# A change to a kernel

A Trainium2 kernel in raw Bass. Each change is traced through the code before it is run; then its result is given, and at the end why.

## The inputs

From the reference program:

~~~python
D_MODEL = 1024
BATCH = 1
SEQ = 1024
DEPTH = 2
GRID_W = 64
CTX_LEN = 256
HEAD_DIM = 64
BLOCK = 128
EPS = 1e-6
ROPE_BASE = 10000.0
DIFF_HEADS = 4
DIFF_V = 2 * HEAD_DIM
SWA_Q_HEADS = 8
SWA_KV_HEADS = 2
SWA_GROUP = SWA_Q_HEADS // SWA_KV_HEADS
WINDOW = 128
MLA_HEADS = 8
MLA_Q_LORA = 512
MLA_KV_LORA = 256
MLA_NOPE = 64
MLA_ROPE = 32
MLA_QK = MLA_NOPE + MLA_ROPE
MLA_V = 64
NA_HEADS = 8
NA_ROWS_MAX = 8
NA_COLS = 16
D_FF = 4 * D_MODEL
N_EVEN = (DEPTH + 1) // 2
N_ODD = DEPTH // 2
EVEN_SPLITS = (DIFF_HEADS * 2 * HEAD_DIM, DIFF_HEADS * 2 * HEAD_DIM, DIFF_HEADS * DIFF_V,
               SWA_Q_HEADS * HEAD_DIM, SWA_KV_HEADS * HEAD_DIM, SWA_KV_HEADS * HEAD_DIM)
ODD_SPLITS = (MLA_Q_LORA, MLA_KV_LORA, MLA_ROPE,
              NA_HEADS * HEAD_DIM, NA_HEADS * HEAD_DIM, NA_HEADS * HEAD_DIM)
EVEN_IN = sum(EVEN_SPLITS)
ODD_IN = sum(ODD_SPLITS)
MIX_OUT = DIFF_HEADS * DIFF_V + SWA_Q_HEADS * HEAD_DIM
kernel_name = 'hybrid_diffusion_prefix_trunk'
~~~

The reference program's inputs, by name, type and shape:

~~~text
x: float32 [1, 1024, 1024]
c: float32 [1, 1024]
ctx: float32 [1, 256, 1024]
c_ctx: float32 [1024]
ada_w: float32 [2, 1024, 6144]
ada_b: float32 [2, 6144]
norm1_g: float32 [2, 1024]
norm2_g: float32 [2, 1024]
w_out: float32 [2, 1024, 1024]
mlp_w1: float32 [2, 1024, 4096]
mlp_w2: float32 [2, 4096, 1024]
ev_w_in: float32 [1, 1024, 2304]
diff_q_g: float32 [1, 64]
diff_k_g: float32 [1, 64]
diff_lam: float32 [1, 4, 64]
diff_subln_g: float32 [1, 128]
swa_q_g: float32 [1, 64]
swa_k_g: float32 [1, 64]
swa_sink: float32 [1, 8]
od_w_in: float32 [1, 1024, 2336]
mla_qa_g: float32 [1, 512]
mla_kva_g: float32 [1, 256]
mla_wq_up: float32 [1, 512, 768]
mla_wkv_up: float32 [1, 256, 1024]
mla_q_g: float32 [1, 96]
mla_k_g: float32 [1, 96]
na_q_g: float32 [1, 64]
na_k_g: float32 [1, 64]
na_rpb: float32 [1, 8, 15, 31]
~~~

## The kernel

This version passes the check below. Parts that the changes do not touch are left out, as marked.

~~~python
from collections import namedtuple
from contextlib import ExitStack, contextmanager
import math
import numpy as np
import concourse.bass as bass
from concourse import mybir
ALU = mybir.AluOpType
ACT = mybir.ActivationFunctionType
AX = mybir.AxisListType
F32 = mybir.dt.float32
F32R = mybir.dt.float32r
P = 128
D_MODEL = 1024
KT = D_MODEL // P
SEQ = 1024
CTX = 256
TOK = SEQ + CTX
NT = TOK // P
LT = SEQ // P
GRID_W = 64
HD = 64
EPS = 1e-6
MASKED = -2.0 ** 100
DIFF_HEADS = 4
LAM_INIT = 0.8 - 0.6 * math.exp(0.0)
# ... lines 26 to 31 stand in the diff
RPB_R, RPB_C = 2 * NA_ROWS - 1, 2 * NA_COLS - 1
PADW = 2 * GRID_W - 1
def f32(ap):
    return ap.bitcast(F32)
class Phases:
    def __init__(self, nc):
        self.nc, self.before = nc, None
    @contextmanager
    def phase(self, name, sems):
        st = ExitStack()
        s = namedtuple("Semaphores", sems)(*[st.enter_context(self.nc.semaphore(f"{name}_{n}")) for n in sems.split()])
        yield s
        if self.before is not None:
            self.before[0].close()
        self.before = (st, s)
    def clear_before(self, sp):
        if self.before is not None:
            for sem in self.before[1]:
                sp.sem_clear(sem)
    def end(self):
        with self.nc.Block() as block:
            @block.sync
            def _(sp):
# ... lines 55 to 60 left out
def shape_constants():
    out = {}
    def rope(rot):
        t = np.arange(SEQ, dtype=np.int32)
        row, col = (t // GRID_W).astype(np.float32), (t % GRID_W).astype(np.float32)
# ... lines 66 to 73 left out
        both = np.stack([cos, sin]).astype(np.float32)
# ... lines 75 to 79 left out
    before, after = np.where(c >= q, 0, MASKED), np.where(c <= q, 0, MASKED)
# ... lines 81 to 86 left out
    out["cmaskT"] = np.tile(col.T, (2, 2))
    first, last = np.zeros((2, P, P), np.float32)
# ... lines 89 to 93 left out
class Core:
    def __init__(self, nc, st, ins, out):
        self.nc, self.ins, self.out = nc, ins, out
        self.phases = Phases(nc)
        def sb(name, shape, dt=F32):
            return st.enter_context(nc.sbuf_tensor(name, shape, dt))
# ... lines 100 to 104 left out
        self.ones = sb("ones_sb", [P, P])
        self.identr = sb("identr_sb", [P, P], F32R)
        self.onesr = sb("onesr_sb", [P, P], F32R)
        self.eps = sb("eps_sb", [P, 1])
        self.ps = st.enter_context(nc.psum_tensor("ps", [P, 8, 512], F32))
# ... lines 110 to 121 left out
        self.bias = dram("rpb_bias", [GRID_W, NA_HEADS * RPB_R, GRID_W])
        self.biasT = dram("rpb_biasT", [GRID_W, RPB_R + 1, NA_HEADS, GRID_W])
def opening(k):
# ... lines 125 to 127 left out
    with k.phases.phase("open", names) as s, ExitStack() as st:
        def sb(name, shape, dt=F32):
            return st.enter_context(nc.sbuf_tensor(name, shape, dt))
        HALF = D_MODEL // 2
        HF = HALF // P
        N_HALVES = 6 * D_MODEL // HALF
        XB, WB = 4, 3
        rows = sb("rows", [48, P])
# ... lines 136 to 147 left out
        TB, CB, AB = 0, 4, 6
# ... lines 149 to 153 left out
        with nc.Block() as block:
            @block.sync
            def _(sp):
# ... lines 157 to 174 left out
            def _(pe):
# ... lines 176 to 221 left out
            def _(act):
# ... lines 223 to 254 left out
            def _(dve):
# ... lines 256 to 284 left out
                def modulation(n):
                    j, f0 = n // 2, (n % 2) * HF
                    dve.wait_ge(s.colT, n + 1)
                    part = k.ps[:, CB + n % 2, 0:2 * HF].rearrange("p (f a) -> p f a", a=2)
# ... lines 289 to 320 left out
def project(k, name, layer, w_in, col0, n_cols, units, keeps_h, sums_at=None):
# ... lines 322 to 334 left out
    RAW, LAG, MB, TB = 6, 2, 4, 4
    v_width = max(u.v for u in units)
# ... lines 337 to 341 left out
    with k.phases.phase(name, names) as s, ExitStack() as st:
        def sb(nm, shape, dt=F32):
            return st.enter_context(nc.sbuf_tensor(f"{name}_{nm}", shape, dt))
        wh, wl = sb("wh", [P, KT, n_cols], F32R), sb("wl", [P, KT, n_cols], F32R)
        raw = sb("wraw", [P, RAW, 512])
# ... lines 347 to 363 left out
        with nc.Block() as block:
            @block.sync
            def _(sp):
# ... lines 367 to 415 left out
            def _(pe):
# ... lines 417 to 454 left out
            def _(act):
                def modulate(t, tiles):
# ... lines 457 to 459 left out
                    for f in tiles:
                        a = nc.scalar.activation(h[:, f], h[:, f], ACT.Identity, scale=k.mods[:, layer, 1, f, w:w + 1],
                                                 bias=k.mods[:, layer, 0, f, w:w + 1])
# ... lines 463 to 489 left out
                def values(n):
                    u, x = units[jobs[n][1]], nth_value[n]
                    act.wait_ge(s.mm, n + 1)
                    if x >= 2:
                        act.wait_ge(vd[x % 2], 16 * (x // 2))
                    nc.scalar.copy(vst[:, x % 2, 0:u.v], k.ps[:, n % MB, u.heads * HD:u.heads * HD + u.v]).then_inc(s.vc, 1)
# ... lines 496 to 529 left out
            def _(dve):
# ... lines 531 to 539 left out
                def low_part(n):
                    H, x = units[jobs[n][1]].heads, nth_head[n]
                    dve.wait_ge(s.hi, x + 1)
                    nc.vector.tensor_tensor(qh[:, x % 2, 0:H, 1], y[:, x % 2, 0:H * HD].rearrange("p (h d) -> p h d", d=HD),
                                            f32(qh[:, x % 2, 0:H, 0]), ALU.subtract).then_inc(s.lo, 1)
# ... lines 545 to 607 left out
            def _(pool):
# ... lines 609 to 643 left out
        self.heads_gain, self.gain_scale, self.base, self.values = heads_gain, gain_scale, base, values
        self.width, self.up = rank + extra, w_up.shape[1]
def project_low_rank(k, name, layer, w_in, q, kv):
    nc = k.nc
    H, D, R = MLA_HEADS, MLA_QK, MLA_ROPE
# ... lines 649 to 656 left out
    RT = [x.rank // P for x in ranks]
# ... lines 658 to 660 left out
    RAW, LAG = 3, 2
    IB, LB, UB, TB = (0, 7), 1, 3, 5
    names = ("gains scaled ropec hl0 hl1 wr0 wr1 wr2 whi wlo mm sql rl rli low ah alo at atc up kr kq kb ka ku kc rk kx vc "
             "sqd red y root ri yn w u yf hi lo tr tc qd0 qd1 qd2 qd3 vd")
    with k.phases.phase(name, names) as s, ExitStack() as st:
        def sb(nm, shape, dt=F32):
            return st.enter_context(nc.sbuf_tensor(f"{name}_{nm}", shape, dt))
# ... lines 668 to 671 left out
        raw = sb("raw", [P, RAW, 1024])
# ... lines 673 to 695 left out
        with nc.Block() as block:
            @block.sync
            def _(sp):
# ... lines 699 to 742 left out
            def _(pe):
# ... lines 744 to 807 left out
            def _(act):
# ... lines 809 to 833 left out
                def stage_low(n):
# ... lines 835 to 837 left out
                    rt = RT[jobs[n][1]]
# ... lines 839 to 852 left out
                def roots(n):
                    act.wait_ge(s.red, n + 1)
                    bias = k.eps[:]
                    if n in nth_value:
                        v = nth_value[n]
                        act.wait_ge(s.kb, v + 1)
                        bias = kbias[:, v % 2:v % 2 + 1]
# ... lines 860 to 895 left out
            def _(dve):
                def cut(x):
                    r, f, up = slices[x]
                    dve.wait_ge(s.whi, x + 1)
                    hi, lo = (uh[r][:, f], ul[r][:, f]) if up else (wh[r][:, f], wl[r][:, f])
# ... lines 901 to 916 left out
                def low_part(n):
                    dve.wait_ge(s.hi, n + 1)
                    nc.vector.tensor_tensor(qh[:, n % 2, :, 1], y[:], f32(qh[:, n % 2, :, 0]), ALU.subtract).then_inc(s.lo, 1)
                def heads(n):
                    (t, r), me = jobs[n], n + 1
                    values = n in nth_value
# ... lines 923 to 929 left out
                    dve.wait_ge(s.ri, me)
                    nc.vector.tensor_tensor(y[:, :, 0:w], src, rs[:].unsqueeze(2).broadcast_to([P, H, w]), ALU.mult).then_inc(s.y, 1)
# ... lines 932 to 947 left out
                    for b in range(2):
                        nc.vector.tensor_tensor(v5(u_[:])[:, :, :, b], v5(rot)[:, :, :, 1 - b],
                                                sin[:, :, :, b].broadcast_to([P, H, 2, R // 4]), ALU.mult).then_inc(s.u, 1)
                    dve.wait_ge(s.u, 2 * x + 2)
                    nc.vector.tensor_tensor(rot, rot, rope[:, 0, t].unsqueeze(1).broadcast_to([P, H, R]), ALU.mult).then_inc(s.w, 1)
                    dve.wait_ge(s.w, x + 1)
                    nc.vector.tensor_tensor(rot, rot, u_[:], ALU.add).then_inc(s.yf, 1)
# ... lines 955 to 971 left out
            def _(pool):
# ... lines 973 to 975 left out
                for n in value_jobs:
# ... lines 977 to 979 left out
                    if v:
                        pool.wait_ge(s.rk, v)
                    nc.gpsimd.tensor_tensor(a, kr[:, v % 2], gain[1][:, MLA_NOPE:D], ALU.mult).then_inc(s.ka, 1)
                    pool.wait_ge(s.ka, v + 1)
                    for b in range(2):
                        nc.gpsimd.tensor_tensor(v4(u)[:, :, b], v4(a)[:, :, 1 - b], v4(rope[:, 1, t])[:, :, b], ALU.mult).then_inc(s.ku, 1)
                    pool.wait_ge(s.ku, 2 * v + 2)
                    nc.gpsimd.tensor_tensor(a, a, rope[:, 0, t], ALU.mult).then_inc(s.kc, 1)
                    pool.wait_ge(s.kc, v + 1)
                    if v:
                        pool.wait_ge(s.kx, v)
                    nc.gpsimd.tensor_tensor(done, a, u, ALU.add).then_inc(s.rk, 1)
class BiasSpread:
    NAMES = "zero rows rowsR wide wideR turned bias"
    HR = NA_HEADS * RPB_R
    def __init__(self, k, rpb):
        self.k, self.rpb = k, rpb
    def tiles(self, sb):
        self.rows, self.rowsR = sb("pad_rows", [self.HR, PADW + 1]), sb("pad_rowsR", [self.HR, PADW + 1])
        self.wide = sb("pad_wide", [self.HR, GRID_W * (PADW + 1)])
# ... lines 1000 to 1017 stand in the diff
        sp.dma_start(self.rows[:, mid:mid + RPB_C], self.rpb.rearrange("h r c -> (h r) c")).then_inc(s.rows, 16)
        for r in range(RPB_R):
            at = (RPB_R - 1 - r) * NA_HEADS
            sp.dma_start(self.rowsR[at:at + NA_HEADS, mid:mid + RPB_C], self.rpb[:, r]).then_inc(s.rowsR, 16)
        sp.wait_ge(s.wide, 1)
        sp.dma_start(self.k.bias.rearrange("c r k -> r c k"), self.falling()).then_inc(s.bias, 16)
    def last_store(self, s, sp):
        sp.wait_ge(s.turned, 1)
        sp.dma_start(self.k.biasT[:, 0:RPB_R].rearrange("k r h c -> (r h) k c"), self.turned[:]).then_inc(s.bias, 16)
class Piece:
    def __init__(self, q, runs, masks=(), bias=None):
        self.q, self.masks, self.bias = q, masks, bias
        self.tiles, self.mm, col = [], [], 0
        for key, n in runs:
            for c in range(0, n, P):
                self.tiles.append(((key + c) // P, min(P, n - c)))
            while n:
                m = min(n, 512 - col % 512)
                if self.mm and self.mm[-1][0] + self.mm[-1][2] == col and self.mm[-1][1] + self.mm[-1][2] == key and col % 512:
                    self.mm[-1] = (self.mm[-1][0], self.mm[-1][1], self.mm[-1][2] + m)
                else:
                    self.mm.append((col, key, m))
                col, key, n = col + m, key + m, n - m
        self.width = col
def window_pieces():
    out = []
    for q in range(LT):
        lo, hi = max(0, q - 1), min(LT, q + 2)
        masks = ([(0, CTX)] if q > 0 else []) + ([(1, CTX + (q + 1 - lo) * P)] if q < LT - 1 else [])
        out.append(Piece(q, [(SEQ, CTX), (lo * P, (hi - lo) * P)], masks=masks))
    return out + [Piece(q, [(SEQ, CTX)]) for q in range(LT, NT)]
def neighbour_pieces():
    out = []
    for q in range(LT):
        rows = [min(max(r - NA_ROWS // 2, 0), 2 * LT - NA_ROWS) for r in (2 * q, 2 * q + 1)]
        n = rows[1] - rows[0] + NA_ROWS
        n += n % 2
        out.append(Piece(q, [(SEQ, CTX), (rows[0] * GRID_W, n * GRID_W)],
                         bias=(rows[0] - 2 * q + NA_ROWS - 1, n, rows[1] > rows[0])))
# ... lines 1057 to 1063 left out
class Step:
    def __init__(self, block, key, q, n, first, last):
        self.block, self.key, self.q, self.n, self.first, self.last = block, key, q, n, first, last
def steps_of_head(pieces):
    seen = [[t for t, _ in u.tiles] for u in pieces]
    out, blocks = [], []
    for b, q0 in enumerate(range(0, len(pieces), 4)):
        tiles = range(q0, min(q0 + 4, len(pieces)))
        blocks.append((q0, len(tiles)))
        for key in [LT] + list(range(LT)) + list(range(LT + 1, NT)):
            qs = [q for q in tiles if key in seen[q]]
            if qs:
                assert qs == list(range(qs[0], qs[-1] + 1))
                out.append(Step(b, key, qs[0], len(qs), key == LT, key == NT - 1))
    return out, blocks
def attend(k, name, pieces, heads, load_head, parts, v_width, mix, mix_col, sink=None, bias=None, beside=None):
    nc = k.nc
    NQ = len(pieces)
    PAIRS = heads // 2
    BANK = 512
# ... lines 1084 to 1095 stand in the diff
    place = [V] * NU
# ... lines 1097 to 1120 stand in the diff
        top, rowsum = sb("top", [P, 2]), sb("ls", [P, 4])
        o_sb = sb("o", [P, 2, NQ, v_width])
        if sink is not None:
            sinkm, esink = sb("sinkm", [P, BLOCKS, 4]), sb("es", [P, BLOCKS, 4])
            wmask, wband = sb("wm", [P, 2, P], F32R), sb("wb", [P, 3, P], F32R)
            sinks = sb("sinks", [P, heads])
        if bias is not None:
            BR, ND = 2 * NA_ROWS - 2, NA_ROWS - 1
            raw, rawT = sb("br", [P, 2, BR, GRID_W]), sb("brT", [P, 2, ND, P])
            b_sb, bT = sb("b", [P, 2, BR, GRID_W], F32R), sb("bT", [P, 2, 2, ND, P], F32R)
            cmask, cmaskT = sb("cm", [P, GRID_W]), sb("cmT", [P, P])
            rmask = sb("rm", [P, 4, P], F32R)
        mtab = sb("mtab", [P, 5, P]) if sink is not None or bias is not None else None
        tables = 3 if sink is not None or bias is not None else 0
        if beside is not None:
            beside.tiles(sb)
        def rough_scores():
            return k.ps[:, 0:RB].rearrange("p b c -> p (b c)")
        def scores(x):
            return k.ps[:, RB + x % SB]
        def nth(i, x):
            return i * V + x + 1
        def unit_nth(i, u):
            return i * NU + u + 1
        def block_nth(i, b):
            return i * BLOCKS + b + 1
# ... lines 1147 to 1160 left out
        def added(p, t):
            out = []
            if t.key < LT and sink is not None:
                e = t.q - t.key + 1
                out.append((t.q, t.n, wband[:, e:e + t.n].rearrange("p e q -> p (e q)")))
            if t.key < LT and bias is not None:
                e = t.q - t.key + ND // 2
                for part in range(2):
                    out.append((t.q, t.n, bT[:, p, part, e:e + t.n].rearrange("p e q -> p (e q)")))
                for q in range(t.q, t.q + t.n):
                    if pieces[q].bias[2] and abs(t.key - q) == 2:
                        out.append((q, 1, rmask[:, 2 if t.key < q else 3]))
            return out
        with nc.Block() as block:
            @block.sync
            def _(sp):
                k.phases.clear_before(sp)
                if sink is not None:
                    sp.dma_start(mtab[:, 0:2], k.ins["wmask"]).then_inc(s.tab, 16)
                    sp.dma_start(mtab[:, 2:5], k.ins["wband"]).then_inc(s.tab, 16)
                    sp.dma_start(sinks[:], sink.unsqueeze(0).broadcast_to([P, heads])).then_inc(s.tab, 16)
                if bias is not None:
                    sp.dma_start(cmask[:], k.ins["cmask"]).then_inc(s.tab, 16)
                    sp.dma_start(cmaskT[:], k.ins["cmaskT"]).then_inc(s.tab, 16)
                    sp.dma_start(mtab[:, 0:4], k.ins["rmask"]).then_inc(s.tab, 16)
                def fetch(i, p, free):
                    if bias is not None:
                        if free:
                            wait_then_store(sp, s.bp, (i - 1) * 2 + p + 1, s.mk)
# ... lines 1190 to 1196 stand in the diff
                        fetch(0, 1, False)
                        if beside is not None:
                            beside.loads(s, sp)
                    for p in range(2):
                        if not last:
                            fetch(i + 1, p, True)
                        wait_then_store(sp, s.o, i * BLOCKS + (p + 1) * NB, s.mk)
                        dst = mix.rearrange("(t p) d -> p t d", p=P)[:, 0:NQ, bass.ds((i * 2 + p) * v_width + mix_col, v_width)]
                        sp.dma_start(dst, o_sb[:, p]).then_inc(s.st0 if p == 0 else s.st1, 16)
                    if first and beside is not None:
                        beside.last_store(s, sp)
                walk(sp, PAIRS, pair)
                if beside is not None:
                    sp.wait_ge(s.bias, 32)
                sp.wait_ge(s.st0, 16 * PAIRS)
                sp.wait_ge(s.st1, 16 * PAIRS)
            @block.tensor
# ... lines 1214 to 1219 stand in the diff
                    if u % NQ == 0:
                        pe.wait_ge(s.ld0 if p == 0 else s.ld1, i * 16 * loads + 16 * loads)
                        if bias is not None:
                            pe.wait_ge(s.bp, i * 2 + p + 1)
                    if free:
# ... lines 1225 to 1262 stand in the diff
                        pe.wait_ge(s.o, block_nth(i, b - 1))
                    for j in range(head_blocks[b % NB][1]):
                        mm = pe.transpose(k.ps[:, TB, j * P:j * P + v_width + 1], oT_sb[:, b % 2, j * P:(j + 1) * P],
                                          k.ident[0:v_width + 1, 0:v_width + 1])
                    mm.then_inc(s.oT, 1)
                def pair(i, first, last):
                    for x in range(V):
                        if first and x == 0:
# ... lines 1271 to 1292 stand in the diff
                    nc.scalar.activation(esink[:, b, 0:n], sinkm[:, b, 0:n], ACT.Exp).then_inc(s.es, 1)
                def exps(i, x, first):
                    t = head_steps[x % NS]
# ... lines 1296 to 1302 stand in the diff
                        act.wait_ge(s.oT, block_nth(i, b - 2))
                    n = head_blocks[b % NB][1] * P
                    nc.scalar.copy(oT_sb[:, b % 2, 0:n], k.ps[0:v_width + 1, OB, 0:n]).then_inc(s.ocp, 1)
                def pair(i, first, last):
# ... lines 1307 to 1322 stand in the diff
                    nc.vector.tensor_copy(wmask[:], mtab[:, 0:2]).then_inc(s.rt, 1)
# ... lines 1324 to 1345 stand in the diff
                        nc.vector.tensor_reduce(top[:, u % 2:u % 2 + 1], here, AX.X, ALU.max).then_inc(s.top, 1)
                        dve.wait_ge(s.top, unit_nth(i, u))
                        nc.vector.tensor_scalar(m, top[:, u % 2:u % 2 + 1], sinks[:, bass.ds(i * 2 + p, 1)], -1.0,
                                                ALU.max, ALU.mult).then_inc(s.nm, 1)
                        dve.wait_ge(s.nm, unit_nth(i, u))
                    else:
# ... lines 1352 to 1358 stand in the diff
                        if not first:
                            dve.wait_ge(s.es, block_nth(i - 1, b))
                        nc.vector.tensor_scalar(sinkm[:, b, 0:n], f32(negmax[:, b, 0:n]), sinks[:, bass.ds(i * 2 + p, 1)], None,
                                                ALU.add).then_inc(s.sm, 1)
                def result(i, b, first):
                    p, (q0, n) = b // NB, head_blocks[b % NB]
                    me = block_nth(i, b)
                    turned = k.ps[:, TB].rearrange("p (j c) -> p j c", c=P)[:, 0:n]
                    dve.wait_ge(s.oT, me)
                    total = turned[:, :, v_width]
                    if sink is not None:
                        dve.wait_ge(s.es, me)
                        nc.vector.tensor_tensor(rowsum[:, 0:n], total, esink[:, b, 0:n], ALU.add).then_inc(s.ls, 1)
                        dve.wait_ge(s.ls, me)
                        total = rowsum[:, 0:n]
                    nc.vector.reciprocal(rowsum[:, 0:n], total).then_inc(s.ri, 1)
                    dve.wait_ge(s.ri, me)
                    if not first and b % NB == 0:
# ... lines 1377 to 1396 stand in the diff
                if beside is not None:
                    beside.on_gpsimd(s, pool)
def stacked_loader(qk, q_base, k_index, v_dram, v_index, v_width, n_q):
# ... lines 1400 to 1423 stand in the diff
    def load(sp, i, p, place, placeT, sem):
        first_row = (i * 2 + p) * RPB_R + 1
        for q in range(2):
            sp.dma_start(place[q * GRID_W:(q + 1) * GRID_W],
                         k.bias[:, bass.ds(first_row - q, 2 * NA_ROWS - 2)]).then_inc(sem, 16)
            for key in range(2):
                first = 1 + q - key
                rows = k.biasT[:, first:first + 2 * NA_ROWS - 2].rearrange("k (d two) h c -> k d two h c", two=2)[:, :, 0]
                sp.dma_start(placeT[key * GRID_W:(key + 1) * GRID_W, :, q * GRID_W:(q + 1) * GRID_W],
                             rows[:, :, bass.ds(i * 2 + p, 1)].squeeze(2)).then_inc(sem, 16)
    return load
def attend_diff(k, name, ins):
    nc = k.nc
    pieces = [Piece(q, [(0, TOK)]) for q in range(LT)] + [Piece(q, [(SEQ, CTX)]) for q in range(LT, NT)]
    NQ, V, PAIRS, DV = NT, 2 * NT, DIFF_HEADS // 2, 2 * HD
    names = "ld0 ld1 lam lp lr le l1 nl S mx ex r1 c mix T ev pv r0 o st0 st1"
    with k.phases.phase(name, names) as s, ExitStack() as st:
        def sb(nm, shape, dt=F32):
            return st.enter_context(nc.sbuf_tensor(f"{name}_{nm}", shape, dt))
        q_sb = sb("q", [P, 2, 2, TOK], F32R)
        k_sb = sb("k", [P, 2, 2, 2, TOK], F32R)
        v_sb = sb("v", [P, 2, NT, DV])
        e_sb = sb("e", [P, 3, 2, TOK])
        pt_sb = sb("pt", [P, 2, NT, P])
        negmax = sb("nm", [P, 2, 2])
        rowsum = sb("ls", [P, 4, 2])
        r1, coef, r0 = sb("r1", [P, 2]), sb("c", [P, 2]), sb("r0", [P, 2])
        o_sb = sb("o", [P, 2, NQ, DV])
        lam4, lprod, lsum, nlam = sb("lam4", [P, 4, HD]), sb("lprod", [P, 2, HD]), sb("lsum", [P, 2]), sb("nlam", [P, 1])
        TB, OB = 6, 7
        def scores(b):
            return k.ps[:, 3 * b:3 * b + 3].rearrange("p b c -> p (b c)")
        def nth(i, v):
            return i * V + v + 1
# ... lines 1458 to 1468 left out
        with nc.Block() as block:
            @block.sync
            def _(sp):
                k.phases.clear_before(sp)
                sp.dma_start(lam4[:], ins["diff_lam"][0].unsqueeze(0).broadcast_to([P, 4, HD])).then_inc(s.lam, 16)
                def fetch(i, p):
                    sem = s.ld0 if p == 0 else s.ld1
                    hd = i * 2 + p
                    for m in range(2):
                        sp.dma_start(f32(q_sb[:, p, m]), k.qkA[hd * 2 + m]).then_inc(sem, 16)
                        for part in range(2):
                            for half in range(2):
                                sp.dma_start(f32(k_sb[half * HD:(half + 1) * HD, p, m, part]),
                                             k.qkA[8 + hd * 2 + m, part * HD:(part + 1) * HD]).then_inc(sem, 16)
                    sp.dma_start(v_sb[:, p], k.vA.rearrange("(t p) d -> p t d", p=P)[:, :, hd * DV:(hd + 1) * DV]).then_inc(sem, 16)
                fetch(0, 0)
                fetch(0, 1)
                for i in range(PAIRS):
                    for p in range(2):
                        sp.wait_ge(s.o, i * V + (p + 1) * NQ)
# ... lines 1489 to 1491 left out
                        sp.dma_start(dst, o_sb[:, p]).then_inc(s.st0 if p == 0 else s.st1, 16)
# ... lines 1493 to 1495 left out
            def _(pe):
# ... lines 1497 to 1517 left out
                def values(i, v, c):
                    u = pieces[v % NQ]
                    nt = len(u.tiles)
                    pe.wait_ge(s.ev, turn_nth(i, v, c))
                    if c == 0 and (i or v):
                        pe.wait_ge(s.o, nth(i, v - 1))
                    for x in range(4 * c, min(4 * c + 4, nt)):
                        mm = pe.matmul(k.ps[:, OB, 0:DV], pt_sb[:, v % 2, x], v_sb[:, v // NQ, u.tiles[x][0]],
                                       start=(x == 0), stop=(x == nt - 1))
                    if c == turns(v) - 1:
                        mm.then_inc(s.pv, 1)
# ... lines 1529 to 1544 left out
            def _(act):
# ... lines 1546 to 1556 left out
                def evacuate(i, v, c):
# ... lines 1558 to 1560 left out
                    lo, hi = 4 * c, min(4 * c + 4, len(pieces[v % NQ].tiles))
# ... lines 1562 to 1577 left out
            def _(dve):
# ... lines 1579 to 1633 left out
def layer_end(k, name, layer, n_tok, parts, w_out, w1, w2, subln=None, following=None):
# ... lines 1635 to 1637 left out
    SB = len(chunks)
    C, F, U = FF // FFC, FFC // P, FFC // P + KT
    NP, NU = len(parts), len(parts) * KT
# ... lines 1641 to 1643 left out
    AB = A_COLS // P
    RB = 4
# ... lines 1646 to 1658 left out
    with k.phases.phase(name, names) as s, ExitStack() as st:
        def sb(nm, shape, dt=F32):
            return st.enter_context(nc.sbuf_tensor(f"{name}_{nm}", shape, dt))
# ... lines 1662 to 1664 left out
        rows = nc.alloc_sbuf_tensor_at(f"{name}_rows", [P, RB, D_MODEL], F32, offset=at)
        plain = nc.alloc_sbuf_tensor_at(f"{name}_plain", [P, F, n_tok], F32, offset=at + F * n_tok * 4)
        assert at + 2 * F * n_tok * 4 == nc.sbuf_base and RB * D_MODEL <= F * n_tok
        raw = sb("raw", [P, 2, KT, P])
# ... lines 1669 to 1679 left out
        top = at - 2 * KT * n_tok * 4
# ... lines 1681 to 1689 left out
        def nth(c, e):
            return NU + c * U + e + 1
        def x_nth(c, n):
            return NU + c * KT + n + 1
        def places(e):
# ... lines 1695 to 1697 left out
        def turned(t):
# ... lines 1699 to 1701 left out
        with nc.Block() as block:
            @block.sync
            def _(sp):
# ... lines 1705 to 1749 left out
            def _(pe):
# ... lines 1751 to 1865 left out
            def _(act):
# ... lines 1867 to 1892 left out
                def modulate(p, f):
# ... lines 1894 to 1896 left out
                    nc.scalar.activation(here, here, ACT.Identity, scale=k.mods[:, layer, 4, f, m:m + 1],
                                         bias=k.mods[:, layer, 3, f, m:m + 1]).then_inc(s.fm, 1)
                    act.wait_ge(s.fm, p * KT + f + 1)
                    nc.scalar.copy(hh[:, f, c0:c0 + w], here).then_inc(s.hh, 1)
                def cut(c, e, first):
                    wh, _, nf = places(e)
# ... lines 1903 to 1968 left out
            def _(dve):
# ... lines 1970 to 2013 left out
                def split(p, f):
# ... lines 2015 to 2088 left out
                def modulation_part(c, f, first):
# ... lines 2090 to 2096 left out
                    for w in range(2):
                        if f == 0:
                            part = nc.vector.tensor_scalar(a_acc[:, w], a_raw, k.sil2[:, f, w:w + 1], None, ALU.mult)
# ... lines 2100 to 2176 left out
~~~

## The check

Each version is built for the chip and then run in the instruction-level simulator with its race detector on. The run must end, and the outputs must be finite and agree with the reference within bounds. A version can fail by a data race, a semaphore race, a deadlock, NaN or inf, wrong values, a read of memory that it has not written, or a refusal by the build. The simulator fills memory that was never written with NaN and refuses most reads of bytes that still belong to an earlier tile.

## Change 1, to the kernel above

~~~diff
--- before.py
+++ after.py
@@ -26,6 +26,7 @@
 FF = 4 * D_MODEL
 FFC = 512
 NEXT_BANK = 5
+SLICE = 4
 MLA_HEADS, MLA_QK, MLA_NOPE, MLA_ROPE, MLA_V = 8, 96, 64, 32, 64
 MLA_QL, MLA_KVL = 512, 256
 NA_HEADS, NA_COLS, NA_ROWS = 8, 16, 8
@@ -1000,18 +1001,22 @@
         self.turned = sb("pad_turned", [self.HR, GRID_W, GRID_W])
     def falling(self):
         return self.wide[:, GRID_W - 1:GRID_W - 1 + GRID_W * PADW].rearrange("r (c j) -> r c j", c=GRID_W)[:, :, :GRID_W]
+    def in_slices(self, copy):
+        for c in range(0, GRID_W, SLICE):
+            last = copy(slice(c, c + SLICE))
+        return last
     def on_gpsimd(self, s, pool):
         nc = self.k.nc
         copies = self.wide[:].rearrange("r (c j) -> r c j", c=GRID_W)
         nc.gpsimd.memset(self.rows[:], 0.0).then_inc(s.zero, 1)
         nc.gpsimd.memset(self.rowsR[:], 0.0).then_inc(s.zero, 1)
         pool.wait_ge(s.rows, 16)
-        nc.gpsimd.tensor_copy(copies, self.rows[:].unsqueeze(1).to_broadcast([self.HR, GRID_W, PADW + 1])).then_inc(s.wide, 1)
+        self.in_slices(lambda c: nc.gpsimd.tensor_copy(copies[:, c], self.rows[:].unsqueeze(1).to_broadcast([self.HR, SLICE, PADW + 1]))).then_inc(s.wide, 1)
         pool.wait_ge(s.rowsR, 16 * RPB_R)
         pool.wait_ge(s.bias, 16)
-        nc.gpsimd.tensor_copy(copies, self.rowsR[:].unsqueeze(1).to_broadcast([self.HR, GRID_W, PADW + 1])).then_inc(s.wideR, 1)
+        self.in_slices(lambda c: nc.gpsimd.tensor_copy(copies[:, c], self.rowsR[:].unsqueeze(1).to_broadcast([self.HR, SLICE, PADW + 1]))).then_inc(s.wideR, 1)
         pool.wait_ge(s.wideR, 1)
-        nc.gpsimd.tensor_copy(self.turned[:], self.falling().rearrange("r c j -> r j c")).then_inc(s.turned, 1)
+        self.in_slices(lambda c: nc.gpsimd.tensor_copy(self.turned[:, :, c], self.falling()[:, c].rearrange("r c j -> r j c"))).then_inc(s.turned, 1)
     def loads(self, s, sp):
         sp.wait_ge(s.zero, 2)
         mid = (PADW - RPB_C) // 2
@@ -1084,12 +1089,13 @@
     head_steps, head_blocks = steps_of_head(pieces)
     NS, NB = len(head_steps), len(head_blocks)
     V, NU, BLOCKS = 2 * NS, 2 * NQ, 2 * NB
-    PT = 4
+    split = parts == "three"
+    PT, LAG = 4, 3 if split else 2
     assert V % PT == 0
     wide = max(p.width for p in pieces)
     RB = -(-wide // BANK)
-    SB = 2 if RB == 3 else 4
-    OB, TB = 6, 7
+    SB = 5 - RB
+    EB, OB, TB = 5, 6, 7
     loads = load_head(None, None, None, None, None, None)
     last_step = [max(x for x in range(V) if (x // NS) * NB + head_steps[x % NS].block == b) for b in range(BLOCKS)]
     first_step = [0] + [x + 1 for x in last_step[:-1]]
@@ -1097,24 +1103,36 @@
     for u in 2 * list(reversed(range(NU))):
         b = (u // NQ) * NB + u % NQ // 4
         following = place[u + 1] if u + 1 < NU else place[0] + V
-        place[u] = min(first_step[b] - 2, following - max(1, NS // NQ))
+        place[u] = min(first_step[b] - 3, following - max(1, NS // NQ))
     def maxima_at(x):
         return [(n, u) for n in range(2) for u in range(NU) if place[u] + n * V == x]
+    def extremes_at(x):
+        return [(n, b) for n in range(2) for b in range(BLOCKS) if first_step[b] - 1 + n * V == x]
+    def biases_at(x):
+        return [(n, p, y) for n in range(2) for p in range(2) for y in range(4) if place[p * NQ] - 8 + y + n * V == x]
     def blocks_at(x, later):
         return [(n, b) for n in range(2) for b in range(BLOCKS) if last_step[b] + later == x + n * V]
     def after(later):
         return [b for b in range(BLOCKS) if last_step[b] + later >= V]
-    names = "ld0 ld1 st0 st1 tab rt vone R top nm sm dg S ex pv ocp oT es ls ri o mk bl0 bl1 bh bp"
+    names = "ld0 ld1 st0 st1 tab rt vone kone vh vl R top nm sm dg xp row S pf ex lo pv ocp oT es ls ri o mk bl0 bl1 bh bp"
     if beside is not None:
         names += " " + beside.NAMES
     with k.phases.phase(name, names) as s, ExitStack() as st:
         def sb(nm, shape, dt=F32):
             return st.enter_context(nc.sbuf_tensor(f"{name}_{nm}", shape, dt))
-        rows = MLA_QK if parts == "three" else P
-        q_sb = sb("q", [rows, 2, 2 if parts == "three" else 1, TOK], F32R)
-        k_sb = sb("k", [rows, 2, 2, TOK], F32R)
+        D = MLA_QK if split else HD
+        if split:
+            q_sb, k_sb = sb("q", [D + 1, 2, 2, TOK], F32R), sb("k", [D + 1, 2, 2, TOK], F32R)
+            q_top, k_top = q_sb[:, :, 0], k_sb[:, :, 0]
+        else:
+            q_sb, k_sb = sb("q", [2 * D, 2, 1, TOK], F32R), sb("k", [2 * D, 2, 1, TOK], F32R)
+            q_ext, k_ext = sb("qe", [D + 1, 2, TOK], F32R), sb("ke", [D + 1, 2, TOK], F32R)
+            q_top, k_top = q_ext[:], k_ext[:]
         v_sb = sb("v", [P, 2, NT, v_width + 1])
         pt_sb = sb("pt", [P, PT, BANK])
+        if split:
+            vh, vl = sb("vh", [P, 2, NT, v_width + 1], F32R), sb("vl", [P, 2, NT, v_width + 1], F32R)
+            ph, pl = sb("ph", [P, PT, BANK], F32R), sb("pl", [P, PT, BANK], F32R)
         diag = sb("diag", [P, BLOCKS, 4, P], F32R)
         negmax = sb("nm", [P, BLOCKS, 4], F32R if sink is not None else F32)
         oT_sb = sb("oT", [v_width + 1, 2, BANK])
@@ -1190,7 +1208,8 @@
                         bias(sp, i, p, raw[:, p], rawT[:, p], s.bl0 if p == 0 else s.bl1)
                     if free:
                         wait_then_store(sp, s.pv, (i - 1) * V + (p + 1) * NS, s.mk)
-                    load_head(sp, i, p, (q_sb[:, p], k_sb[:, p], v_sb[:, p, :, 0:v_width]), None, s.ld0 if p == 0 else s.ld1)
+                    more = (None, None) if split else (q_top[0:D, p], k_top[0:D, p])
+                    load_head(sp, i, p, (q_sb[:, p], k_sb[:, p], v_sb[:, p, :, 0:v_width], *more), None, s.ld0 if p == 0 else s.ld1)
                 def pair(i, first, last):
                     if first:
                         fetch(0, 0, False)
@@ -1214,6 +1233,7 @@
             def _(pe):
                 if tables:
                     pe.wait_ge(s.rt, 1 if sink is None else 2)
+                pe.wait_ge(s.kone, 1)
                 pe.wait_ge(s.vone, 1)
                 def rough(i, u, free):
                     p, piece = u // NQ, pieces[u % NQ]
@@ -1225,38 +1245,53 @@
                         pe.wait_ge(s.top, unit_nth(i, u - 1))
                     for c, key, n in piece.mm:
                         more = [m for m in rough_added(p, piece) if c <= m[0] < c + n]
-                        mm = pe.matmul(rough_scores()[:, c:c + n], q_sb[:, p, 0, piece.q * P:(piece.q + 1) * P],
-                                       k_sb[:, p, 0, key:key + n], start=True, stop=not more)
+                        r = D if split else 2 * D
+                        mm = pe.matmul(rough_scores()[:, c:c + n], q_sb[0:r, p, 0, piece.q * P:(piece.q + 1) * P],
+                                       k_sb[0:r, p, 0, key:key + n], start=True, stop=not more)
                         for y, (col, w, addend) in enumerate(more):
                             mm = pe.matmul(rough_scores()[:, col:col + w], k.identr[:], addend, start=False, stop=(y == len(more) - 1))
                     mm.then_inc(s.R, 1)
+                def extreme(i, b, free):
+                    p, (q0, n) = b // NB, head_blocks[b % NB]
+                    pe.wait_ge(s.dg, unit_nth(i, p * NQ + q0 + n - 1))
+                    if free:
+                        pe.wait_ge(s.row, block_nth(i, b - 1))
+                    pe.matmul(k.ps[:, EB, 0:n * P], k.onesr[:], diag[:, b, 0:n].rearrange("p e q -> p (e q)"),
+                              start=True, stop=True).then_inc(s.xp, 1)
                 def score(i, x, first):
                     p, t = x // NS, head_steps[x % NS]
                     b = p * NB + t.block
-                    q0, nq = head_blocks[t.block]
+                    keys, qs = slice(t.key * P, (t.key + 1) * P), slice(t.q * P, (t.q + t.n) * P)
                     out = scores(x)[:, 0:t.n * P]
-                    prods = ((0, 0), (1, 0), (0, 1)) if parts == "three" else ((0, 0), (1, 0))
+                    prods = ((1, 0), (0, 1)) if split else ((0, 0),)
+                    r = D if split else 2 * D
                     if not (first and x < SB):
                         pe.wait_ge(s.ex, nth(i, x - SB))
                     for y, (kp, qp) in enumerate(prods):
-                        pe.matmul(out, k_sb[:, p, kp, t.key * P:(t.key + 1) * P], q_sb[:, p, qp, t.q * P:(t.q + t.n) * P],
-                                  start=(y == 0), stop=False)
+                        pe.matmul(out, k_sb[0:r, p, kp, keys], q_sb[0:r, p, qp, qs], start=(y == 0), stop=False)
                     for q, n, addend in added(p, t):
                         pe.matmul(scores(x)[:, (q - t.q) * P:(q - t.q + n) * P], k.identr[:], addend, start=False, stop=False)
                     if t.first:
-                        pe.wait_ge(s.dg, unit_nth(i, p * NQ + q0 + nq - 1))
-                    pe.matmul(out, k.onesr[:], diag[:, b, t.q - q0:t.q - q0 + t.n].rearrange("p e q -> p (e q)"),
-                              start=False, stop=True).then_inc(s.S, 1)
+                        pe.wait_ge(s.row, block_nth(i, b))
+                    pe.matmul(out, k_top[:, p, keys], q_top[:, p, qs], start=False, stop=True).then_inc(s.S, 1)
                 def values(i, x, first):
                     x = x % V
                     p, t = x // NS, head_steps[x % NS]
                     b = p * NB + t.block
                     q0 = head_blocks[t.block][0]
-                    pe.wait_ge(s.ex, nth(i, x))
+                    if split:
+                        pe.wait_ge(s.lo, nth(i, x))
+                        if x % NS == 0:
+                            pe.wait_ge(s.vl, i * 2 + p + 1)
+                    else:
+                        pe.wait_ge(s.ex, nth(i, x))
                     if t.first and not (first and b == 0):
                         pe.wait_ge(s.ocp, block_nth(i, b - 1))
-                    pe.matmul(k.ps[0:v_width + 1, OB, (t.q - q0) * P:(t.q - q0 + t.n) * P], v_sb[:, p, t.key],
-                              pt_sb[:, x % PT, 0:t.n * P], start=t.first, stop=t.last).then_inc(s.pv, 1)
+                    prods = ((vh, ph), (vl, ph), (vh, pl)) if split else ((v_sb, pt_sb),)
+                    for y, (v, e) in enumerate(prods):
+                        mm = pe.matmul(k.ps[0:v_width + 1, OB, (t.q - q0) * P:(t.q - q0 + t.n) * P], v[:, p, t.key],
+                                       e[:, x % PT, 0:t.n * P], start=(t.first and y == 0), stop=(t.last and y == len(prods) - 1))
+                    mm.then_inc(s.pv, 1)
                 def turn(i, b, first):
                     pe.wait_ge(s.ocp, block_nth(i, b))
                     if not (first and b == 0):
@@ -1271,22 +1306,37 @@
                             for u in range(NU):
                                 if place[u] < 0:
                                     rough(0, u, u > 0)
+                            extreme(0, 0, False)
                         score(i, x, first)
                         for n, u in maxima_at(x):
                             if not (last and n):
                                 rough(i + n, u, True)
-                        for n, b in blocks_at(x, 3):
+                        for n, b in extremes_at(x):
+                            if not (last and n):
+                                extreme(i + n, b, True)
+                        for n, b in blocks_at(x, LAG + 1):
                             if not (first and n):
                                 turn(i - n, b, first)
-                        if not (first and x < 2):
-                            values(i - 1 if x < 2 else i, x - 2, first)
+                        if not (first and x < LAG):
+                            values(i - 1 if x < LAG else i, x - LAG, first)
                 walk(pe, PAIRS, pair)
-                values(PAIRS - 1, V - 2, False)
-                values(PAIRS - 1, V - 1, False)
-                for b in after(3):
+                for x in range(V - LAG, V):
+                    values(PAIRS - 1, x, False)
+                for b in after(LAG + 1):
                     turn(PAIRS - 1, b, False)
             @block.scalar
             def _(act):
+                if split:
+                    act.wait_ge(s.vone, 1)
+                def extreme_row(i, b, free):
+                    p, (q0, n) = b // NB, head_blocks[b % NB]
+                    act.wait_ge(s.xp, block_nth(i, b))
+                    if free:
+                        act.wait_ge(s.S, nth(i - 1, last_step[b]))
+                    nc.scalar.copy(q_top[D:D + 1, p, q0 * P:(q0 + n) * P], k.ps[D:D + 1, EB, 0:n * P]).then_inc(s.row, 1)
+                def values_high(i, p):
+                    act.wait_ge(s.ld0 if p == 0 else s.ld1, i * 16 * loads + 16 * loads)
+                    nc.scalar.copy(vh[:, p], v_sb[:, p]).then_inc(s.vh, 1)
                 def sink_exp(i, b):
                     act.wait_ge(s.sm, block_nth(i, b))
                     n = head_blocks[b % NB][1]
@@ -1296,7 +1346,11 @@
                     act.wait_ge(s.S, nth(i, x))
                     if not (first and x < PT):
                         act.wait_ge(s.pv, nth(i, x - PT))
-                    nc.scalar.activation(pt_sb[:, x % PT, 0:t.n * P], scores(x)[:, 0:t.n * P], ACT.Exp).then_inc(s.ex, 1)
+                    if split:
+                        nc.scalar.activation(pt_sb[:, x % PT, 0:t.n * P], scores(x)[:, 0:t.n * P], ACT.Exp).then_inc(s.pf, 1)
+                        nc.scalar.activation(ph[:, x % PT, 0:t.n * P], scores(x)[:, 0:t.n * P], ACT.Exp).then_inc(s.ex, 1)
+                    else:
+                        nc.scalar.activation(pt_sb[:, x % PT, 0:t.n * P], scores(x)[:, 0:t.n * P], ACT.Exp).then_inc(s.ex, 1)
                 def take_sums(i, b, first):
                     act.wait_ge(s.pv, nth(i, last_step[b]))
                     if not (first and b < 2):
@@ -1307,16 +1361,24 @@
                     for x in range(V):
                         if sink is not None and x in first_step:
                             sink_exp(i, first_step.index(x))
+                        if first and x == 0:
+                            extreme_row(0, 0, False)
                         exps(i, x, first)
-                        for n, b in blocks_at(x, 2):
+                        for n, b in extremes_at(x):
+                            if not (last and n):
+                                extreme_row(i + n, b, n or not first)
+                        if split and x % NS == 0:
+                            values_high(i, x // NS)
+                        for n, b in blocks_at(x, LAG):
                             if not (first and n):
                                 take_sums(i - n, b, first and not n)
                 walk(act, PAIRS, pair)
-                for b in after(2):
+                for b in after(LAG):
                     take_sums(PAIRS - 1, b, False)
             @block.vector
             def _(dve):
                 nc.vector.memset(v_sb[:, :, :, v_width:], 1.0).then_inc(s.vone, 1)
+                nc.vector.tensor_copy(k_top[D:D + 1], k.ones[D:D + 1, 0:1].unsqueeze(2).broadcast_to([1, 2, TOK])).then_inc(s.kone, 1)
                 if tables:
                     dve.wait_ge(s.tab, 16 * tables)
                 if sink is not None:
@@ -1324,22 +1386,24 @@
                     nc.vector.tensor_copy(wband[:], mtab[:, 2:5]).then_inc(s.rt, 1)
                 if bias is not None:
                     nc.vector.tensor_copy(rmask[:], mtab[:, 0:4]).then_inc(s.rt, 1)
-                def head_bias(i, p, free):
-                    dve.wait_ge(s.bl0 if p == 0 else s.bl1, i * 6 * 16 + 6 * 16)
-                    if free:
-                        dve.wait_ge(s.S, nth(i - 1, (p + 1) * NS - 1))
-                    nc.vector.tensor_tensor(b_sb[:, p], raw[:, p], cmask[:].unsqueeze(1).broadcast_to([P, BR, GRID_W]), ALU.add)
-                    nc.vector.tensor_tensor(rawT[:, p], rawT[:, p], cmaskT[:].unsqueeze(1).broadcast_to([P, ND, P]),
-                                            ALU.add).then_inc(s.bh, 1)
-                    dve.wait_ge(s.bh, i * 4 + 2 * p + 1)
-                    nc.vector.tensor_copy(bT[:, p, 0], rawT[:, p]).then_inc(s.bh, 1)
-                    dve.wait_ge(s.bh, i * 4 + 2 * p + 2)
-                    nc.vector.tensor_tensor(bT[:, p, 1], rawT[:, p], f32(bT[:, p, 0]), ALU.subtract).then_inc(s.bp, 1)
+                def head_bias(i, p, y, free):
+                    if y == 0:
+                        dve.wait_ge(s.bl0 if p == 0 else s.bl1, i * 6 * 16 + 6 * 16)
+                        if free:
+                            dve.wait_ge(s.S, nth(i - 1, (p + 1) * NS - 1))
+                        nc.vector.tensor_tensor(b_sb[:, p], raw[:, p], cmask[:].unsqueeze(1).broadcast_to([P, BR, GRID_W]), ALU.add)
+                    elif y == 1:
+                        nc.vector.tensor_tensor(rawT[:, p], rawT[:, p], cmaskT[:].unsqueeze(1).broadcast_to([P, ND, P]),
+                                                ALU.add).then_inc(s.bh, 1)
+                    elif y == 2:
+                        dve.wait_ge(s.bh, i * 4 + 2 * p + 1)
+                        nc.vector.tensor_copy(bT[:, p, 0], rawT[:, p]).then_inc(s.bh, 1)
+                    else:
+                        dve.wait_ge(s.bh, i * 4 + 2 * p + 2)
+                        nc.vector.tensor_tensor(bT[:, p, 1], rawT[:, p], f32(bT[:, p, 0]), ALU.subtract).then_inc(s.bp, 1)
                 def maximum(i, u, first):
                     p, q = u // NQ, u % NQ
                     b, j = p * NB + q // 4, q % 4
-                    if bias is not None and q == 0:
-                        head_bias(i, p, not first)
                     dve.wait_ge(s.R, unit_nth(i, u))
                     here, m = rough_scores()[:, 0:pieces[q].width], negmax[:, b, j:j + 1]
                     if sink is not None:
@@ -1352,7 +1416,7 @@
                         nc.vector.tensor_reduce(m, here, AX.X, ALU.max, negate=True).then_inc(s.top, 1)
                         dve.wait_ge(s.top, unit_nth(i, u))
                     if not first:
-                        dve.wait_ge(s.S, nth(i - 1, last_step[b]))
+                        dve.wait_ge(s.xp, block_nth(i - 1, b))
                     nc.vector.tensor_scalar(diag[:, b, j], k.ident[:], f32(m), None, ALU.mult).then_inc(s.dg, 1)
                     n = head_blocks[b % NB][1]
                     if sink is not None and j == n - 1:
@@ -1377,20 +1441,39 @@
                         dve.wait_ge(s.st0 if p == 0 else s.st1, i * 16)
                     nc.vector.tensor_tensor(o_sb[:, p, q0:q0 + n], turned[:, :, 0:v_width],
                                             rowsum[:, 0:n].unsqueeze(2).broadcast_to([P, n, v_width]), ALU.mult).then_inc(s.o, 1)
+                def values_low(i, p):
+                    dve.wait_ge(s.vh, i * 2 + p + 1)
+                    nc.vector.tensor_tensor(vl[:, p], v_sb[:, p], f32(vh[:, p]), ALU.subtract).then_inc(s.vl, 1)
+                def low_part(i, x):
+                    x = x % V
+                    n = head_steps[x % NS].n * P
+                    dve.wait_ge(s.ex, nth(i, x))
+                    nc.vector.tensor_tensor(pl[:, x % PT, 0:n], pt_sb[:, x % PT, 0:n], f32(ph[:, x % PT, 0:n]), ALU.subtract).then_inc(s.lo, 1)
                 def pair(i, first, last):
                     for x in range(V):
                         if first and x == 0:
+                            for y in range(4 if bias is not None else 0):
+                                head_bias(0, 0, y, False)
                             for u in range(NU):
                                 if place[u] < 0:
                                     maximum(0, u, True)
+                        if split and not (first and x == 0):
+                            low_part(i - 1 if x == 0 else i, x - 1)
+                        if split and x % NS == 1:
+                            values_low(i, x // NS)
+                        for n, p, y in biases_at(x) if bias is not None else ():
+                            if not (last and n):
+                                head_bias(i + n, p, y, n or not first)
                         for n, u in maxima_at(x):
                             if not (last and n):
                                 maximum(i + n, u, first and not n)
-                        for n, b in blocks_at(x, 3):
+                        for n, b in blocks_at(x, LAG + 1):
                             if not (first and n):
                                 result(i - n, b, first)
                 walk(dve, PAIRS, pair)
-                for b in after(3):
+                if split:
+                    low_part(PAIRS - 1, V - 1)
+                for b in after(LAG + 1):
                     result(PAIRS - 1, b, False)
             @block.gpsimd
             def _(pool):
@@ -1400,24 +1483,25 @@
     def load(sp, i, p, places, _, sem):
         if sp is None:
             return 6
-        q_sb, k_sb, v_sb = places
+        q_sb, k_sb, v_sb, q_top, k_top = places
         h, kh, vh = i * 2 + p, k_index(i, p), v_index(i, p)
         one = lambda x: qk[bass.ds(x, 1)].squeeze(0)
         sp.dma_start(f32(q_sb[:, 0, 0:n_q]), one(h + q_base)[:, 0:n_q]).then_inc(sem, 16)
-        for part in range(2):
-            for half in range(2):
-                sp.dma_start(f32(k_sb[half * HD:(half + 1) * HD, part]), one(kh)[part * HD:(part + 1) * HD]).then_inc(sem, 16)
+        for half in range(2):
+            sp.dma_start(f32(k_sb[half * HD:(half + 1) * HD, 0]), one(kh)[0:HD]).then_inc(sem, 16)
+        sp.dma_start(f32(q_top[:, 0:n_q]), one(h + q_base)[0:HD, 0:n_q]).then_inc(sem, 16)
+        sp.dma_start(f32(k_top), one(kh)[HD:2 * HD]).then_inc(sem, 16)
         sp.dma_start(v_sb, v_dram.rearrange("(t p) d -> p t d", p=P)[:, :, bass.ds(vh * v_width, v_width)]).then_inc(sem, 16)
     return load
 def parts_loader(k):
     def load(sp, i, p, places, _, sem):
         if sp is None:
             return 3
-        q_sb, k_sb, v_sb = places
+        q_sb, k_sb, v_sb, _, _ = places
         h = i * 2 + p
         one = lambda x: k.qkC[bass.ds(x, 1)].squeeze(0).rearrange("a r q -> r a q")
-        sp.dma_start(f32(q_sb[:, :, 0:SEQ]), one(h)[:, :, 0:SEQ]).then_inc(sem, 16)
-        sp.dma_start(f32(k_sb), one(h + MLA_HEADS)).then_inc(sem, 16)
+        sp.dma_start(f32(q_sb[0:MLA_QK, :, 0:SEQ]), one(h)[:, :, 0:SEQ]).then_inc(sem, 16)
+        sp.dma_start(f32(k_sb[0:MLA_QK]), one(h + MLA_HEADS)).then_inc(sem, 16)
         sp.dma_start(v_sb, k.vC.rearrange("(t p) d -> p t d", p=P)[:, :, bass.ds(h * MLA_V, MLA_V)]).then_inc(sem, 16)
     return load
 def bias_loader(k):
~~~

### Trace

1. Hunks in order.
   - `SLICE = 4`: a new module constant.
   - `BiasSpread`: three GpSimd copies over `wide` and `turned` become 16 slices each; only the last slice increments `wide`, `wideR` or `turned`.
   - `attend` constants: `LAG` is 3 or 2, `SB = 5 - RB`, and bank `EB = 5` is new.
   - Placement: `place` moves one step earlier; `extremes_at` and `biases_at` are new.
   - Semaphores `kone vh vl xp row pf lo` are added.
   - Tiles: `q_sb`/`k_sb` change shape; `q_ext`, `k_ext`, `vh`, `vl`, `ph`, `pl` are new.
   - PE: `extreme` is new; `score` takes the negated maximum from row D of `q_top`; `values` makes three products when split.
   - ACT: `extreme_row`, `values_high` and a second exponential. DVE: `kone`, `head_bias` in four parts, `values_low`, `low_part`.
   - Loaders: five places instead of three.

2. BiasSpread. `copies[:, c]` is [120, 4, 128] and the broadcast has the same shape. `turned[:, :, c]` is [120, 64, 4], and `falling()[:, c]` rearranged is the same. Slices 0, 4, ..., 60 cover 64. Does an increment on the last slice cover the earlier ones? The Trainium skill's GPSIMD page says completion needs all eight cores, and each core takes its queue in order, so the sixteenth slice's completion follows every core's earlier share. Partitions are not exchanged between cores. Closed.

3. Algebra when not split. Formerly the products were k_hi and k_lo, each against stacked q_hi and q_lo. Now `k_sb` holds k_hi on both halves, giving k_hi·(q_hi+q_lo). `k_top` takes `one(kh)[HD:2 * HD]`, which is k_lo, and `q_top` takes q_hi. Only lo·lo is dropped. The loader issues q, two k, q_top, k_top and v: six, matching `return 6`.

4. Algebra when split. `prods = ((1, 0), (0, 1))` plus `k_top`·`q_top` on 97 rows gives lo·hi, hi·lo and hi·hi. Row 96 of part 1 is never written, but those products read `0:r` with r = 96. Row D of `k_top` comes from DVE (`kone`, which PE waits for), and row D of `q_top` from ACT (`row`). Start partitions 64 and 96 are quadrant starts. Closed.

5. `extreme`. `onesr` against `diag` puts the negated maximum on every partition of bank 5; ACT copies partition D. PE waits `s.row` for block b-1 before rewriting the bank, and `block_nth(i, -1)` is `i * BLOCKS`, the end of the previous pair. `maximum` rewrites `diag` after `xp` of the previous pair. `extreme_row` rewrites q_top's row after `s.S` of that block's last step one pair earlier. Closed.

6. Split values. Does `pl`, slot x%4, get overwritten while `values(x-4)` reads it? `low_part` waits `ex(x)`, ACT's `exps(x)` waits `pv(x-4)`, and `pv(x-4)` follows `lo(x-4)`. The same chain covers `pt_sb` and `ph`. `vh` is rewritten after the load, which SP issues after `pv` of that head; `vl` follows `vh`. Closed.

7. Lags and deadlock. ACT loop x needs PE loop x at most: `exps(x)` needs S(x) and pv(x-4), and PE runs `values(x-4)` in loop x-1 at LAG 3. `take_sums` at last_step + LAG needs the values that PE issues in that same loop. PE's score with `t.first` needs `row`, issued by ACT in loop x-1. No cycle is visible.

8. Score banks. Window pieces: widest 256 + 3·128 = 640, so RB = 2 and `SB = 5 - RB` = 3. Scores use banks 2, 3, 4; EB, OB and TB are 5, 6, 7. Neighbour pieces: widest 256 + 10·64 = 896, again RB = 2 and SB = 3. For a split kernel with pieces of 1280, RB = 3 and SB = 2. Banks do not overlap by region.

9. Does the slot count agree with the wait? `scores(x)` is `k.ps[:, RB + x % SB]`, with x running from 0 to V-1 inside each pair and starting at 0 again. `score` waits `s.ex, nth(i, x - SB)`, counted over pairs as `i * V + x + 1`. The two agree across a pair boundary only if V is a multiple of SB. The assertion covers `V % PT == 0`, PT = 4; SB was 4 or 2 before, and is now 3 or 2.

10. V for the window. Blocks are query tiles 0-3, 4-7, 8-9. Block 0 sees keys 0-4 and the two context tiles: 7 steps. Block 1 sees keys 3-7 and context: 7. Block 2 sees context: 2. NS = 16, V = 32, and 32 % 3 = 2. The neighbour pieces give keys 0-5 plus 2 and keys 2-7 plus 2, so NS = 16 and V = 32 as well.

11. By hand at the boundary. Within pair i, x = 29 uses bank 2 + 2 = 4, x = 30 uses bank 2, x = 31 uses bank 3. In pair i+1, x = 0 uses bank 2 and waits `ex >= (i+1)*32 - 2`, which is the exponential of x = 29. Bank 2 was last filled by x = 30, whose exponential is not covered. Next, x = 1 uses bank 3 and waits for x = 30's exponential, while bank 3 holds x = 31. A middle trip, x = 10, uses bank 3 and waits for x = 7, also bank 3: right there.

12. Does another PE wait close it? PE loop 31 of the window holds score(31), waiting ex of x = 28; `extreme(i+1, 0)`, waiting `dg` and a `row` that ACT wrote in loop 29 (first_step[5] = 30); and `values(29)`, waiting ex of x = 29. No turn falls on 31, since last_step is 6, 13, 15, 22, 29, 31 and 29 + 3 = 32. The `row` wait for block 0 of pair i+1, which comes after ACT's `exps(31)`, stands only before the last product, so it does not hold back `pe.matmul(out, k_sb[0:r, p, kp, keys], ..., start=(y == 0))`. The first DVE units of pair i+1 wait on `R`, `top`, `nm` and `xp`, and the last of a block on `es` too, none of which follows ex of x = 30. Nothing orders the write of bank 2 after ACT's read of x = 30.

13. Reach. With 8 heads, PAIRS = 4, so the boundary occurs. The body of `walk` is left out, but `pair` takes x from `range(V)` each time. The Trainium skill's PSUM page makes a TensorE write against a ScalarE read of one bank and quadrant a collision.

14. The rest, briefly. `head_bias` parts keep their order and semaphore counts. The removed `diag` wait on `S` is replaced by `xp`, and PE no longer reads `diag` in `score`. The loaders' other shapes fit.

15. Weighing. The single fault found is the three-bank score ring restarted at each pair of 32 steps: PE overwrites a bank that ACT has not been ordered to finish. It lacks an ordering on every schedule, so the race detector should report it; wrong values would come only behind it.

Verdict before the run: it fails with a data race (chance of passing: 4 in 100).

### Result

The version failed with a data race.

~~~text
PsumBankConflict: PSUM bank conflict (core 0): PE WRITE(ps) and the earlier Activation READ(ps) both use PSUM bank 2, partitions 0-31, and nothing orders them: the earlier instruction is Activation instruction #391 and engine PE is only synchronized with Activation instructions through #389.
Prior Instruction I-5538 : ACT Activation wait:S[ab_pv]>=27 out=[dt.float32@ab_pt_set+1024:[[2048, 128], [1, 256]]] in=[dt.float32@ps_set+1024:[[4096, 128], [1, 256]], 0, 1, 0] func=ActivationFunctionType.Exp  update:S[ab_ex]++1
Current Instruction I-4590 :  PE Matmult wait:S[ab_ex]>=R[PE_tmp_4587] out=[dt.float32@ps_set+1024:[[4096, 128], [1, 512]]] in=[dt.float32r@ab_q_set:[[2560, 128], [1, 512]], dt.float32r@ab_k_set+1024:[[2560, 128], [1, 128]]] start_tensor_calc=True stop_tensor_calc=False tile_size=(128, 128) tile_position=(0, 0) 
~~~

## Trying a fix

Steps 9 to 12 found it: `ab_pv>=27` marks pair step 30, read from bank 2 by #391. PE stands at #389, block 5's row copy. `score(0)` needs the bank's true previous user. The same pair-wrap slip also skips `head_bias(0, 1, 0)`, placed at step -1.

~~~diff
--- before.py
+++ after.py
@@ -1267,5 +1267,5 @@
                     r = D if split else 2 * D
                     if not (first and x < SB):
-                        pe.wait_ge(s.ex, nth(i, x - SB))
+                        pe.wait_ge(s.ex, nth(i, x - SB if x >= SB else -1 - (V - 1 - x) % SB))
                     for y, (kp, qp) in enumerate(prods):
                         pe.matmul(out, k_sb[0:r, p, kp, keys], q_sb[0:r, p, qp, qs], start=(y == 0), stop=False)
@@ -1453,6 +1453,6 @@
                     for x in range(V):
                         if first and x == 0:
-                            for y in range(4 if bias is not None else 0):
-                                head_bias(0, 0, y, False)
+                            for p, y in [(p, y) for p in range(2) for y in range(4) if place[p * NQ] - 8 + y < 0] if bias is not None else ():
+                                head_bias(0, p, y, False)
                             for u in range(NU):
                                 if place[u] < 0:
~~~

Steps 0, 1, 2 now await exponentials 30, 31, 29 of the previous pair, the last users of banks 2, 3, 4. ACT reaches these without needing the new pair's scores, so no cycle appears. With 8 query tiles, likely for the neighbours, `place[8]` is 7, and the prologue now also runs head 1's part 0, leaving parts 1 to 3 at steps 0 to 2. Another hidden fault remains the main risk. Chance of passing: 80 in 100.

The patched version passed the check.

The run confirms that the patched version passes the whole check; no chip ran it. The longer wait cures the bank fault and keeps the three banks. The `head_bias` hunk was not tested alone. "Placed at step -1" rests on eight neighbour tiles, a guess at the left-out end of `neighbour_pieces`. That hunk gives up an overlap: head 1's first load is now awaited before the first maxima. No further place shows.

## Why change 1 failed

The reuse of a ring slot must be ordered after the slot's last user, by its own wait or by some other ordering. Where the index restarts each pair while the count runs on, a wait for `x - SB` alone gives this only if the pair length is a multiple of the ring. Otherwise the wait must follow the restart, or some other ordering must cover the slot's last user. `SB = 2 if RB == 3 else 4` gave that before the change, since 4 divides 32.

The second rule is for work placed by step number: in the first pair nothing runs at a negative step, so the prologue must. Before the change `maximum` called `head_bias` whole at `q == 0`. With eight tiles, `place[8]` is 7, and part 0 of head 1 falls one step before pair 0, so pair 0 never writes `b_sb[:, 1]` and skips its `s.bl1` wait, while parts 1 to 3 still read and rewrite `rawT[:, 1]`. The reads of `b_sb` are in left-out lines.

The Trainium skill's PSUM page makes a TensorE write against a ScalarE read of one bank and quadrant a `PSUM_COLLISION`, with wrong data in the reader. A chip would be harmed where the two overlap, and also where PE's write comes before ACT's read.

The trace in hindsight. Steps 9, 11 and 12 decided it, and they hold. Step 14 is false where it says "`head_bias` parts keep their order and semaphore counts", given the eight neighbour tiles that step 10's V = 32 implies: pair 0 never runs part 0 of head 1. Step 15's "The single fault found" misses this. The message does not show that fault, and no run had it alone; the patched version mends it in the prologue. Steps 10 and 13 rest partly on left-out lines (the end of `neighbour_pieces`, `walk`). The failing run settles that nothing else orders the bank reuse.

To carry over. When a change alters a ring's size, check that the trip count of the loop that restarts its index is a multiple of the new size, or that the reuse wait follows the restart, or that some other ordering covers the slot's last user. When work is placed by computed step numbers, check that no first-trip entry falls below zero unless a prologue runs it.
